# A change to a kernel

A Trainium2 kernel in Tile for eight cores. Each change is traced through the code before it is run; then its result is given, and at the end why.

## The inputs

From the reference program:

~~~python
D_MODEL = 1024
BATCH = 1
SEQ = 256
DEPTH = 1
MEM_LEN = 256
DIFF_HEADS = 4
DIFF_HEAD_DIM = 64
DIFF_WIDTH = DIFF_HEADS * 2 * DIFF_HEAD_DIM
MOBA_HEADS = 8
MOBA_HEAD_DIM = 64
MOBA_WIDTH = MOBA_HEADS * MOBA_HEAD_DIM
MIX_WIDTH = DIFF_WIDTH + MOBA_WIDTH
MOBA_BLOCK = 256
MOBA_TOPK = 3
Q_BLOCK = 128
ROPE_THETA = 500000.0
ROT_DIM = 64 // 4
MEM_HEADS = 4
MEM_HEAD_DIM = D_MODEL // MEM_HEADS
N_EXPERTS = 32
TOP_K = 4
D_FF = D_MODEL
SWIGLU_ALPHA = 1.702
SWIGLU_LIMIT = 7.0
LN_EPS = 1e-5
RMS_EPS = 1e-5
DEEPNORM_ALPHA = (2.0 * DEPTH) ** 0.25
DEEPNORM_BETA = (8.0 * DEPTH) ** -0.25
kernel_name = "hybrid_diffattn_moba_memxattn_moe_deepnorm"
~~~

The reference program's inputs, by name, type and shape, before any split over the cores:

~~~text
x: bfloat16 [1, 256, 1024]
mem: bfloat16 [1, 256, 1024]
w_in: bfloat16 [1, 1024, 3072]
diff_lambda_q1: bfloat16 [1, 64]
diff_lambda_k1: bfloat16 [1, 64]
diff_lambda_q2: bfloat16 [1, 64]
diff_lambda_k2: bfloat16 [1, 64]
diff_subln_g: bfloat16 [1, 128]
w_mix_out: bfloat16 [1, 1024, 1024]
ln1_g: bfloat16 [1, 1024]
ln1_b: bfloat16 [1, 1024]
mem_ln_g: bfloat16 [1024]
mem_ln_b: bfloat16 [1024]
w_mem_q: bfloat16 [1, 1024, 1024]
w_mem_kv: bfloat16 [1, 1024, 2048]
w_mem_o: bfloat16 [1, 1024, 1024]
ln2_g: bfloat16 [1, 1024]
ln2_b: bfloat16 [1, 1024]
w_router: bfloat16 [1, 1024, 32]
b_router: bfloat16 [1, 32]
w_mlp1: bfloat16 [1, 32, 1024, 2048]
b_mlp1: bfloat16 [1, 32, 2048]
w_mlp2: bfloat16 [1, 32, 1024, 1024]
b_mlp2: bfloat16 [1, 32, 1024]
ln3_g: bfloat16 [1, 1024]
ln3_b: bfloat16 [1, 1024]
~~~

## The kernel

This version passes the check below.

~~~python
import ml_dtypes
import numpy as np
import concourse.bass as bass
from concourse import mybir
BF = mybir.dt.bfloat16
F32 = mybir.dt.float32
OP = mybir.AluOpType
ACTF = mybir.ActivationFunctionType
AX = mybir.AxisListType
ET = mybir.EngineType
GROUPS = [list(range(8))]
ALPHA = 2.0 ** 0.25
LAMBDA_INIT = 0.2
SWIGLU_ALPHA = 1.702
SWIGLU_LIMIT = 7.0
CAP = 64
NWT = 21
NA = 7
GATES = {0: "msnd", 2: "oc0", 6: "mix", 11: "n1", 18: "xat", 21: "h2T", 22: "tiny"}
def input_shard_spec():
    every = ("core_a", "core_b", "hbm")
    pair = ("core_a", "core_b")
    return {
        "w_mlp1": (None, every, None, None),
        "b_mlp1": (None, every, None),
        "w_mlp2": (None, every, None, None),
        "b_mlp2": (None, every, None),
        "w_mem_q": (None, None, pair),
        "w_mem_o": (None, pair, None),
    }
def _bf(a):
    return np.ascontiguousarray(a).astype(ml_dtypes.bfloat16)
def _const_tables():
    eye = np.eye(128, dtype=np.float32)
    rot = np.zeros((128, 128), np.float32)
    for base in (0, 64):
        for i in range(8):
            rot[base + i, base + 8 + i] = -1.0
            rot[base + 8 + i, base + i] = 1.0
    tri = np.triu(np.ones((128, 128), np.float32), 1)
    asum = np.zeros((128, 32), np.float32)
    atok = np.zeros((128, 2, 32), np.float32)
    for r in range(8):
        for p in range(16):
            asum[r * 16 + p, (r % 2) * 16 + p] = 1.0
            for t in range(2):
                atok[r * 16 + p, t, t * 16 + p] = 1.0
    iota = np.tile(np.arange(CAP, dtype=np.float32), (128, 1))
    sel_e = np.zeros((128, 4, CAP), np.float32)
    for e in range(4):
        sel_e[e, e] = 1.0
    expand = np.zeros((128, 128), np.float32)
    for c in range(4):
        expand[c, c * 32:(c + 1) * 32] = 1.0
    expand_m = np.zeros((128, 128), np.float32)
    for c in range(4):
        expand_m[c, c::4] = 1.0
    early = np.stack([eye, rot.T, expand, expand_m], 1)
    late = np.concatenate([tri, asum, atok.reshape(128, 64), iota, sel_e.reshape(128, 4 * CAP)], axis=1)
    tables = []
    for pid in range(8):
        t = pid % 2
        diff = 1.0 if pid < 4 else 0.0
        qpos = t * 128 + np.arange(128)
        kpos = np.concatenate([t * 128 + np.arange(128), (1 - t) * 128 + np.arange(128)])
        mask = np.where(kpos[None, :] <= qpos[:, None], 0.0, -1e30).astype(np.float32)
        flags = np.tile(np.array([diff, 1.0 - diff], np.float32), (128, 1))
        selx = np.zeros((128, 2, 32), np.float32)
        for a in range(2):
            tt = t if a == 0 else 1 - t
            for p in range(16):
                selx[pid * 16 + p, a, tt * 16 + p] = 1.0
        tables.append(np.concatenate([mask, selx.reshape(128, 64), flags], axis=1))
    core = np.stack(tables)
    freq = 500000.0 ** (-np.arange(0, 16, 2, dtype=np.float64) / 16)
    rope = []
    for t in range(2):
        pos = np.concatenate([t * 128 + np.arange(128), (1 - t) * 128 + np.arange(128)])
        ang = freq[:, None] * pos[None, :]
        cs = np.tile(np.cos(ang), (2, 1))
        sn = np.tile(np.sin(ang), (2, 1))
        rope.append(np.concatenate([cs, sn], axis=1))
    blk = np.zeros((128, 128), np.float32)
    for i in range(128):
        blk[i, i % 32::32] = 1.0 / 1024
    blk_m = np.kron(np.eye(32), np.ones((4, 4))) / 1024
    blks = np.concatenate([blk, blk_m], axis=1).astype(np.float32)
    return _bf(early), _bf(core), _bf(late), np.stack(rope).astype(np.float32), blks
def kernel(tc, ins, outs):
    nc = tc.nc
    early_np, core_np, late_np, rope_np, blk_np = _const_tables()
    c_early = nc.inline_tensor(early_np, name="cearly")
    c_core = nc.inline_tensor(core_np, name="ccore")
    c_late = nc.inline_tensor(late_np, name="clate")
    c_rope = nc.inline_tensor(rope_np, name="crope")
    c_blk = nc.inline_tensor(blk_np, name="cblk")
    pid = nc.sync.partition_id()
    half = pid % 2
    kind = pid // 4
    group = (pid // 2) % 2
    head = pid // 2
    with (
        tc.sbuf_pool(name="cst", bufs=1) as cst,
        tc.sbuf_pool(name="wk", bufs=1) as wk,
        tc.psum_pool(name="ps", bufs=1) as ps,
    ):
        def psum1(shape, dtype=F32):
            return ps.tile(shape, dtype, name="p1", tag="p1", bufs=4)
        def psum2(shape, dtype=F32):
            return ps.tile(shape, dtype, name="p2", tag="p2", bufs=2)
        def xtile(shape, dtype, name):
            return wk.tile(shape, dtype, name=name, tag="x", bufs=4)
        def atile(shape, dtype, name):
            return wk.tile(shape, dtype, name=name, tag="a", bufs=NA)
        x = ins["x"][0]
        ce = cst.tile([128, 4, 128], BF, name="ce")
        memo = wk.tile([128, 256], BF, name="memo")
        xo = wk.tile([128, 256], BF, name="xo")
        xs = xtile([128, 2, 1024], BF, "xs")
        win = [xtile([128, 8, 256], BF, "win_q"), xtile([128, 8, 256], BF, "win_k"), atile([128, 8, 256], BF, "win_v")]
        cr = cst.tile([128, 512], F32, name="cr")
        cb = cst.tile([128, 256], F32, name="cb")
        cl = cst.tile([128, late_np.shape[1]], BF, name="cl")
        cc_ = cst.tile([128, core_np.shape[2]], BF, name="cc_")
        wmix = atile([128, 2, 1024], BF, "wmix")
        wkk = atile([128, 8, 256], BF, "wkk")
        wkvv = atile([128, 8, 256], BF, "wkvv")
        wq = atile([128, 8, 256], BF, "wq")
        wo = atile([128, 2, 1024], BF, "wo")
        w_in = ins["w_in"][0].rearrange("(k p) n -> p k n", p=128)
        w_kv = ins["w_mem_kv"][0].rearrange("(k p) n -> p k n", p=128)
        base = kind * 1536 + group * 256
        nc.scalar.dma_start(out=ce[:], in_=c_early[:, :, :])
        nc.scalar.dma_start(out=cb[:], in_=c_blk[:, :])
        tiny = cst.tile([1, 2], F32, name="tiny")
        nc.vector.memset(tiny[:], 0.0)
        nc.scalar.activation(tiny[:, 1:2], tiny[:, 0:1], ACTF.Exp)
        order = tc.manual_schedule()
        order.__enter__()
        warm = cst.tile([128, 512], BF, name="warm")
        nc.vector.memset(warm[:], 0.0)
        nc.vector.memset(cr[:, 0:256], 1.0)
        nc.vector.memset(cr[:, 256:512], 0.0)
        def fill(dst, n):
            for _ in range(n):
                nc.tensor.matmul(dst, warm[:, 0:128], warm[:, 0:dst.shape[-1]], start=True, stop=True)
        nc.sync.dma_start(out=xs[:, 0], in_=x[bass.ds(half * 128, 128), :])
        nc.sync.dma_start(out=xs[:, 1], in_=x[bass.ds(128 - half * 128, 128), :])
        nc.sync.dma_start(out=win[0][:], in_=w_in[:, :, bass.ds(base, 256)])
        nc.sync.dma_start(out=win[1][:], in_=w_in[:, :, bass.ds(base + 512, 256)])
        for r in (0, 64):
            nc.sync.dma_start(out=cr[r:r + 16, :], in_=c_rope[bass.ds(half, 1), :, :].rearrange("a p n -> p (a n)"))
        nc.sync.dma_start(out=cc_[:], in_=c_core[bass.ds(pid, 1), :, :].rearrange("a p n -> p (a n)"))
        nc.sync.dma_start(out=win[2][:], in_=w_in[:, :, bass.ds(base + 1024, 256)])
        nc.sync.dma_start(out=wmix[:], in_=ins["w_mix_out"][0][bass.ds(kind * 512 + group * 256, 256), :].rearrange("(s p) n -> p s n", s=2))
        nc.sync.dma_start(out=wkk[:], in_=w_kv[:, :, bass.ds(head * 256, 256)])
        nc.sync.dma_start(out=wkvv[:], in_=w_kv[:, :, bass.ds(head * 256 + 1024, 256)])
        nc.sync.dma_start(out=cl[:], in_=c_late[:, :])
        nc.sync.dma_start(out=wq[:], in_=ins["w_mem_q"][0].rearrange("(k p) n -> p k n", p=128))
        nc.sync.dma_start(out=wo[:], in_=ins["w_mem_o"][0].rearrange("(k p) n -> p k n", p=128))
        gpid = nc.gpsimd.partition_id()
        nc.gpsimd.dma_start(out=memo[:], in_=ins["mem"].rearrange("a (s q) (c f) -> s (a q c) f", s=8, c=4)[bass.ds(gpid, 1), :, :].rearrange("s q f -> (s q) f"))
        lnp = atile([4, 8, 256], BF, "lnp")
        for i, n in enumerate(("mem_ln_g", "mem_ln_b")):
            nc.gpsimd.dma_start(out=lnp[:, i], in_=ins[n].rearrange("(c f) -> c f", c=4))
        nhalf = cst.tile([128, 2], F32, name="nhalf")
        nc.gpsimd.memset(nhalf[:], -0.5)
        ones_r = cst.tile([1, 128], BF, name="ones_r")
        nc.gpsimd.memset(ones_r[:], 1.0)
        ones_f = cst.tile([1, 128], F32, name="ones_f")
        nc.gpsimd.memset(ones_f[:], 1.0)
        lrow = cst.tile([1, 5, 128], BF, name="lrow")
        for i, n in enumerate(("diff_lambda_q1", "diff_lambda_q2", "diff_lambda_k1", "diff_lambda_k2")):
            nc.gpsimd.dma_start(out=lrow[:, i, 0:64], in_=ins[n][:, :])
        nc.gpsimd.dma_start(out=lrow[:, 4], in_=ins["diff_subln_g"][:, :])
        wr = cst.tile([128, 8, 32], BF, name="wr")
        br = cst.tile([1, 32], BF, name="br")
        b1 = cst.tile([128, 2048], BF, name="b1")
        b2 = cst.tile([128, 1024], BF, name="b2")
        ones = cst.tile([128, 128], BF, name="ones")
        c4p = wk.tile([128, 2, 128], BF, name="c4p")
        ident = ce[:, 0]
        rotT = ce[:, 1]
        expand = ce[:, 2]
        expand_m = ce[:, 3]
        o = 0
        def take(n):
            nonlocal o
            a = cl[:, o:o + n]
            o += n
            return a
        tri = take(128)
        asum = take(32)
        atok = take(64).rearrange("p (a b) -> p a b", a=2)
        iota = take(CAP)
        sel_e = take(4 * CAP).rearrange("p (e s) -> p e s", e=4)
        mask = cc_[:, 0:256]
        vmask = cst.tile([128, 2, 128], BF, name="vmask")
        nc.gpsimd.memset(vmask[:], 1.0)
        selx = cc_[:, 256:320].rearrange("p (a b) -> p a b", a=2)
        cosT = cr[:, 0:256]
        sinT = cr[:, 256:512]
        blk = cb[:, 0:128]
        blk_m = cb[:, 128:256]
        lng = cst.tile([128, 8, 256], BF, name="lng")
        marks = {}
        def idle_fill(n):
            pf = psum1([128, 512])
            fill(pf[:], n)
        def norm_params(i):
            lp = psum1([128, 512])
            nc.tensor.matmul(lp[:], (expand_m if i == 0 else expand)[0:4], lnp[:, 2 * i:2 * i + 2], start=True, stop=True)
            nc.scalar.copy(lng[:, 2 * i:2 * i + 2].rearrange("p a f -> p (a f)"), lp[:])
        class Norm:
            def __init__(self, i, name, out_dtype=F32):
                self.i, self.name = i, name
                self.st = wk.tile([128, 2], F32, name=name + "_st")
                self.tot = wk.tile([128, 2], F32, name=name + "_tot")
                self.var = wk.tile([128, 1], F32, name=name + "_var")
                self.rstd = wk.tile([128, 1], F32, name=name + "_rstd")
                self.h = wk.tile([128, 256], out_dtype, name=name + "_h")
            def sums(self, psrc, resid):
                junk = wk.tile([128, 256], F32, name="junk", tag="m1", bufs=16)
                if psrc is None:
                    self.s = resid
                    nc.vector.tensor_reduce(self.st[:, 0:1], resid, AX.X, OP.add)
                else:
                    s = wk.tile([128, 256], F32, name="ns", tag="m1", bufs=16)
                    self.s = s[:]
                    nc.vector.scalar_tensor_tensor(self.s, resid, ALPHA, psrc, OP.mult, OP.add, accum_out=self.st[:, 0:1])
                nc.scalar.activation(junk[:], self.s, ACTF.Square, accum_out=self.st[:, 1:2])
            def stats(self):
                self.pst = psum1([128, 2])
                nc.tensor.matmul(self.pst[:], blk_m if self.i == 0 else blk, self.st[:], start=True, stop=True)
            def scale(self):
                nc.vector.tensor_copy(self.tot[:], self.pst[:])
                nc.vector.scalar_tensor_tensor(self.var[:], self.tot[:, 0:1], self.tot[:, 0:1], self.tot[:, 1:2], OP.mult, OP.subtract)
                nc.vector.tensor_scalar(self.var[:], self.var[:], -1.0, 1e-5, OP.mult, OP.add)
                nc.gpsimd.tensor_tensor(self.rstd[:], self.var[:], nhalf[:, 0:1], OP.pow)
            def center(self):
                self.cen = wk.tile([128, 256], F32, name="cen", tag="m1", bufs=16)
                nc.vector.scalar_tensor_tensor(self.cen[:], self.s, self.tot[:, 0:1], lng[:, 2 * self.i], OP.subtract, OP.mult)
            def finish(self):
                nc.vector.scalar_tensor_tensor(self.h[:], self.cen[:], self.rstd[:], lng[:, 2 * self.i + 1], OP.mult, OP.add)
            def split(self):
                self.hl = wk.tile([128, 2, 256], BF, name=self.name + "_hl")
                marks[self.name + "_hi"] = nc.vector.tensor_copy(self.hl[:, 0], self.h[:])
                nc.vector.tensor_tensor(self.hl[:, 1], self.h[:], self.hl[:, 0], OP.subtract)
            def transposes(self):
                self.tp = psum1([128, 4, 128], BF)
                for a in range(4):
                    nc.tensor.transpose(self.tp[:, a], self.hl[:, a // 2, (a % 2) * 128:(a % 2) * 128 + 128], ident)
        pw = psum1([128, 512])
        fill(pw[:], 9)
        n0 = Norm(0, "n0")
        xT = xtile([128, 8, 256], BF, "xT")
        for t in range(2):
            tp = psum1([128, 8, 128], BF)
            for k in range(8):
                nc.tensor.transpose(tp[:, k], xs[:, t, k * 128:(k + 1) * 128], ident)
            nc.vector.tensor_copy(xT[:, 0:4, t * 128:(t + 1) * 128], tp[:, 0:4])
            nc.scalar.copy(xT[:, 4:8, t * 128:(t + 1) * 128], tp[:, 4:8])
        qkr = wk.tile([128, 3, 256], BF, name="qkr")
        v3 = lambda ap: ap.rearrange("p (a b) -> p a b", a=2)
        pqs, prs = [], []
        def project(piece):
            pq = psum1([128, 256])
            pqs.append(pq)
            if piece == 0:
                fill(pq[:], 4)
                for i in range(2):
                    for k in range(8):
                        nc.tensor.matmul(pq[:, i * 128:(i + 1) * 128], win[0][:, k, i * 128:(i + 1) * 128], xT[:, k, 0:128], start=k == 0, stop=k == 7)
            else:
                i = piece - 1
                for k in range(8):
                    nc.tensor.matmul(pq[:], win[1][:, k, i * 128:(i + 1) * 128], xT[:, k, :], start=k == 0, stop=k == 7)
            qk = wk.tile([128, 256], BF, name="qk", bufs=2)
            nc.scalar.copy(qk[:], pq[:])
            return qk
        def rotate(piece, qk):
            pq = pqs[piece]
            if piece == 0:
                cs = cosT[:, 0:128].unsqueeze(1).to_broadcast([128, 2, 128])
                sn = sinT[:, 0:128].unsqueeze(1).to_broadcast([128, 2, 128])
            else:
                cs, sn = v3(cosT), v3(sinT)
            pr = psum2([128, 256])
            nc.tensor.matmul(pr[:], rotT, qk[:], start=True, stop=True)
            t1 = wk.tile([128, 256], F32, name="t1", tag="m1", bufs=16)
            t2 = wk.tile([128, 256], F32, name="t2", tag="m1", bufs=16)
            nc.vector.tensor_tensor(v3(t1[:]), v3(pq[:]), cs, OP.mult)
            nc.vector.tensor_tensor(v3(t2[:]), v3(pr[:]), sn, OP.mult)
            nc.vector.tensor_tensor(qkr[:, piece], t1[:], t2[:], OP.add)
        n0.sums(None, memo[:])
        norm_params(0)
        n0.stats()
        n0.scale()
        for i, n in enumerate(("ln1_g", "ln1_b", "ln2_g", "ln2_b", "ln3_g", "ln3_b")):
            nc.gpsimd.dma_start(out=lnp[:, 2 + i], in_=ins[n][0].rearrange("(c f) -> c f", c=4))
        n0.center()
        qk0 = project(0)
        qk1 = project(1)
        rotate(0, qk0)
        qk2 = project(2)
        n0.finish()
        n0.split()
        rotate(1, qk1)
        rotate(2, qk2)
        n0.transposes()
        msnd = wk.tile([128, 512], BF, name="msnd", tag="m1", bufs=16)
        marks["msnd"] = nc.scalar.copy(msnd[:], n0.tp[:].rearrange("f a m -> f (a m)"))
        mrcv = wk.tile([128, 8, 512], BF, name="mrcv", tag="mr")
        mix_rcv = wk.tile([128, 1024], BF, name="mix_rcv", tag="m2", bufs=6)
        hrcv = xtile([128, 8, 256], BF, "hrcv")
        xat_rcv = wk.tile([128, 1024], BF, name="xat_rcv", tag="m2", bufs=6)
        ccm = tc.collective(replica_groups=GROUPS, shared_outs=[mrcv[:], mix_rcv[:], hrcv[:], xat_rcv[:]], sems=4)
        cc = ccm.__enter__()
        inc = cc.remote_dma_broadcast_einops(mrcv[:], msnd[:], remote_sem=cc.sems[0], repeat="R f e -> S f R e")
        cc.wait_inc(cc.sems[0], inc, acquire=[mrcv[:]])
        pv = psum1([128, 4, 128])
        def values(t):
            for k in range(8):
                nc.tensor.matmul(pv[:, 2 * t:2 * t + 2], xT[:, k, t * 128:(t + 1) * 128], win[2][:, k], start=k == 0, stop=k == 7)
        scs = []
        def scores(i):
            sc = psum2([128, 2, 512])
            scs.append(sc)
            for c in range(2):
                nc.tensor.matmul(sc[:, c, 0:256], ident, mask, start=True, stop=False, skip_group_check=True)
            for c in range(2):
                rows = slice(64 * c, 64 * c + 64)
                nc.tensor.matmul(sc[:, c, 0:256], qkr[rows, 0, i * 128:(i + 1) * 128], qkr[rows, 1 + i], start=False, stop=True, skip_group_check=True)
        values(0)
        scores(0)
        scores(1)
        values(1)
        mx = wk.tile([128, 2, 2], F32, name="mx")
        nmx = wk.tile([128, 2, 2], F32, name="nmx")
        pe = wk.tile([128, 4, 256], BF, name="pe", tag="m2", bufs=6)
        ss = wk.tile([128, 2, 2], F32, name="ss")
        aT = wk.tile([128, 4, 2, 128], BF, name="aT", tag="m2", bufs=6)
        vf = wk.tile([128, 4, 128], BF, name="vf", tag="m1", bufs=16)
        v = [wk.tile([128, 4, 128], BF, name=f"v{c}", tag="m1", bufs=16) for c in range(2)]
        for i in range(2):
            nc.vector.tensor_reduce(mx[:, i], scs[i][:, :, 0:256], AX.X, OP.max)
            nc.vector.tensor_scalar(nmx[:, i], mx[:, i], -0.125, None, OP.mult)
            for c in range(2):
                nc.scalar.activation(pe[:, 2 * i + c], scs[i][:, c, 0:256], ACTF.Exp, bias=nmx[:, i, c:c + 1], scale=0.125, accum_out=ss[:, i, c:c + 1])
        nc.scalar.copy(vf[:], pv[:])
        for i in range(2):
            ap = psum1([128, 4, 128], BF)
            for c in range(2):
                for t in range(2):
                    nc.tensor.transpose(ap[:, 2 * c + t], pe[:, 2 * i + c, t * 128:(t + 1) * 128], ident)
            nc.vector.tensor_copy(aT[:, 2 * i:2 * i + 2].rearrange("p a b c -> p (a b) c"), ap[:])
        flg = cst.tile([128, 2], F32, name="flg")
        nc.vector.tensor_copy(flg[:], cc_[:, 320:322])
        for c in range(2):
            nc.vector.tensor_copy(vmask[:, c, 64 - 64 * c:128 - 64 * c], cc_[:, 320:321].to_broadcast([128, 64]))
        nc.vector.tensor_tensor(v[0][:], vf[:], vmask[:, 0].unsqueeze(1).to_broadcast([128, 4, 128]), OP.mult)
        nc.gpsimd.tensor_tensor(v[1][:], vf[:], vmask[:, 1].unsqueeze(1).to_broadcast([128, 4, 128]), OP.mult)
        lprod = cst.tile([1, 2, 64], F32, name="lprod")
        nc.vector.tensor_tensor(lprod[:], lrow[:, 0:2, 0:64], lrow[:, 2:4, 0:64], OP.mult)
        lsum = cst.tile([1, 2], F32, name="lsum")
        nc.vector.tensor_reduce(lsum[:], lprod[:], AX.X, OP.add)
        lexp = cst.tile([1, 2], F32, name="lexp")
        nc.scalar.activation(lexp[:], lsum[:], ACTF.Exp)
        neglam = cst.tile([1, 1], F32, name="neglam")
        nc.vector.tensor_tensor(neglam[:], lexp[:, 1:2], lexp[:, 0:1], OP.subtract)
        nc.vector.tensor_scalar(neglam[:], neglam[:], -LAMBDA_INIT, None, OP.add)
        lps = psum1([128, 1])
        nc.tensor.matmul(lps[:], ones_f[:], neglam[:], start=True, stop=True)
        sgp = psum1([128, 128])
        nc.tensor.matmul(sgp[:], ones_r[:], lrow[:, 4], start=True, stop=True)
        coef = cst.tile([128, 1], F32, name="coef")
        nc.vector.tensor_scalar(coef[:], lps[:], flg[:, 0:1], flg[:, 1:2], OP.mult, OP.add)
        isd8 = cst.tile([128, 1], F32, name="isd8")
        nc.vector.tensor_scalar(isd8[:], flg[:, 0:1], 1.0 - LAMBDA_INIT, None, OP.mult)
        sgv = cst.tile([128, 128], F32, name="sgv")
        nc.vector.tensor_scalar(sgv[:], sgp[:], isd8[:], flg[:, 1:2], OP.mult, OP.add)
        rs = wk.tile([128, 2, 2], F32, name="rs")
        nc.vector.reciprocal(rs[:], ss[:])
        nc.vector.tensor_scalar(rs[:, :, 1], rs[:, :, 1], coef[:], None, OP.mult)
        ob = wk.tile([128, 2, 128], F32, name="ob", tag="m1", bufs=16)
        oc = wk.tile([128, 2, 128], F32, name="oc", tag="m1", bufs=16)
        sq = wk.tile([128, 2, 128], F32, name="sq", tag="m1", bufs=16)
        ssq = wk.tile([128, 2], F32, name="ssq")
        for i in range(2):
            po = psum1([128, 2, 128])
            for c in range(2):
                for t in range(2):
                    nc.tensor.matmul(po[:, c], aT[:, 2 * i + c, t], v[c][:, 2 * t + i], start=t == 0, stop=t == 1)
            nc.vector.tensor_scalar(ob[:, i], po[:, 1], rs[:, i, 1:2], None, OP.mult)
            marks[f"oc{i}"] = nc.vector.scalar_tensor_tensor(oc[:, i], po[:, 0], rs[:, i, 0:1], ob[:, i], OP.mult, OP.add)
            nc.scalar.activation(sq[:, i], oc[:, i], ACTF.Square, accum_out=ssq[:, i:i + 1])
        idle_fill(6)
        nc.vector.tensor_scalar(ssq[:], ssq[:], 1.0 / 128, 1e-5, OP.mult, OP.add)
        rr = wk.tile([128, 2], F32, name="rr")
        nc.gpsimd.tensor_tensor(rr[:], ssq[:], nhalf[:], OP.pow)
        nc.vector.tensor_scalar(rr[:], rr[:], flg[:, 0:1], flg[:, 1:2], OP.mult, OP.add)
        on = wk.tile([128, 2, 128], BF, name="on")
        otp = psum1([128, 2, 128], BF)
        oT = wk.tile([128, 2, 128], BF, name="oT")
        for i in range(2):
            nc.vector.scalar_tensor_tensor(on[:, i], oc[:, i], rr[:, i:i + 1], sgv[:], OP.mult, OP.mult)
            nc.tensor.transpose(otp[:, i], on[:, i], ident)
        nc.vector.tensor_copy(oT[:], otp[:])
        def project_and_send(lhs, w, name):
            pm = psum2([128, 2, 512])
            for n in range(2):
                for t in range(2):
                    nc.tensor.matmul(pm[:, n], lhs[:, t], w[:, t, n * 512:(n + 1) * 512], start=t == 0, stop=t == 1)
            snd = wk.tile([128, 1024], BF, name=name + "_snd", tag="m2", bufs=6)
            nc.scalar.copy(snd[:, 0:512], pm[:, 0])
            marks[name] = nc.vector.tensor_copy(snd[:, 512:1024], pm[:, 1])
            return snd
        def exchange_rows(cc, sem, rcv, snd):
            inc = cc.remote_dma_broadcast_einops(rcv[:], snd[:], remote_sem=sem, rearrange="R (S p) f -> S (R p) f")
            cc.wait_inc(sem, inc, acquire=[rcv[:]])
        def reduce_received(rcv):
            pm2 = psum1([128, 256])
            for c in range(4):
                nc.tensor.matmul(pm2[32 * c:32 * c + 32, :], asum, rcv[:, c * 256:(c + 1) * 256], start=True, stop=True)
            return pm2
        mix_snd = project_and_send(oT, wmix, "mix")
        exchange_rows(cc, cc.sems[1], mix_rcv, mix_snd)
        pxo = psum1([128, 256])
        for c in range(4):
            for a in range(2):
                nc.tensor.matmul(pxo[32 * c:32 * c + 32, :], selx[:, a], xs[:, a, c * 256:(c + 1) * 256], start=a == 0, stop=a == 1)
        nc.scalar.copy(xo[:], pxo[:])
        mview = mrcv[:].rearrange("f r (l u m c) -> f l u c r m", l=2, u=2, c=4)
        kT = wk.tile([128, 2, 256], F32, name="kT", tag="m2", bufs=6)
        mhi = xtile([128, 8, 256], BF, "mhi")
        for u in range(2):
            nc.vector.tensor_copy(mhi[:, 4 * u:4 * u + 4].rearrange("f c (r m) -> f c r m", r=8), mview[:, 0, u])
        pks = [None, None]
        def keys(d, ks):
            if ks[0] == 0:
                pks[d] = psum1([128, 256])
            pk = pks[d]
            for k in ks:
                for a in range(2):
                    nc.tensor.matmul(pk[:].rearrange("p (r m) -> p r m", r=8), wkk[:, k, d * 128:(d + 1) * 128],
                                     mview[:, a, k % 2, k // 2], start=k + a == 0, stop=k + a == 8)
            if ks[-1] == 7:
                nc.vector.tensor_copy(kT[:, d], pk[:])
        keys(0, range(8))
        pmix = reduce_received(mix_rcv)
        n1 = Norm(1, "n1")
        n1.sums(pmix[:], xo[:])
        norm_params(1)
        keys(1, range(4))
        n1.stats()
        n1.scale()
        n1.center()
        keys(1, range(4, 8))
        n1.finish()
        n1.split()
        n1.transposes()
        hsnd = xtile([128, 8, 256], BF, "hsnd")
        hsv = hsnd[:].rearrange("f (h t) (q p) -> f t h q p", t=2, p=16)
        tpv = n1.tp[:].rearrange("f a (c t p) -> f t (a c) p", c=4, t=2)
        nc.scalar.copy(hsv[:, 1, 0:3], tpv[:, 1].unsqueeze(1).to_broadcast([128, 3, 16, 16]))
        nc.vector.tensor_copy(hsv[:, 0], tpv[:, 0].unsqueeze(1).to_broadcast([128, 4, 16, 16]))
        marks["n1"] = nc.vector.tensor_copy(hsv[:, 1, 3:4], tpv[:, 1].unsqueeze(1).to_broadcast([128, 1, 16, 16]))
        inc = cc.remote_dma_broadcast_einops(hrcv[:], hsnd[:], remote_sem=cc.sems[2], rearrange="R f S e -> S f R e")
        cc.wait_inc(cc.sems[2], inc, acquire=[hrcv[:]])
        nc.gpsimd.dma_start(out=wr[:], in_=ins["w_router"][0].rearrange("(k p) n -> p k n", p=128))
        nc.gpsimd.dma_start(out=br[:], in_=ins["b_router"][:, :])
        nc.gpsimd.memset(ones[:], 1.0)
        nc.gpsimd.memset(c4p[:], 0.0)
        nc.gpsimd.memset(b1[:], 0.0)
        nc.gpsimd.dma_start(out=b1[0:4, :], in_=ins["b_mlp1"][0])
        nc.gpsimd.memset(b2[:], 0.0)
        nc.gpsimd.dma_start(out=b2[0:4, :], in_=ins["b_mlp2"][0])
        pvm = psum2([128, 2, 256])
        vm = wk.tile([128, 2, 256], BF, name="vm", tag="m1", bufs=16)
        for t in range(2):
            for k in range(8):
                nc.tensor.matmul(pvm[:, t], mhi[:, (k % 2) * 4 + k // 2, t * 128:(t + 1) * 128], wkvv[:, k], start=k == 0, stop=k == 7)
        nc.scalar.copy(vm[:], pvm[:])
        norm_params(2)
        norm_params(3)
        hrv = hrcv[:].rearrange("f r (l u c p) -> f l u c r p", l=2, u=2, c=4)
        qT = wk.tile([128, 2, 128], F32, name="qT", tag="m1", bufs=16)
        psm = psum2([128, 256])
        for d in range(2):
            pqm = psum1([128, 128])
            if d == 0:
                fill(pqm[:], 10)
            n = 0
            for k in range(8):
                for a in range(2):
                    nc.tensor.matmul(pqm[:].rearrange("p (r q) -> p r q", r=8), wq[:, k, d * 128:(d + 1) * 128], hrv[:, a, k % 2, k // 2],
                                     start=n == 0, stop=n == 15)
                    n += 1
            nc.vector.tensor_copy(qT[:, d], pqm[:])
        for d in range(2):
            nc.tensor.matmul(psm[:], qT[:, d], kT[:, d], start=d == 0, stop=d == 1)
        mmx = wk.tile([128, 1], F32, name="mmx")
        nc.vector.tensor_reduce(mmx[:], psm[:], AX.X, OP.max)
        nc.vector.tensor_scalar(mmx[:], mmx[:], -0.0625, None, OP.mult)
        mp = wk.tile([128, 256], F32, name="mp", tag="m1", bufs=16)
        msum = wk.tile([128, 1], F32, name="msum")
        nc.scalar.activation(mp[:], psm[:], ACTF.Exp, bias=mmx[:], scale=0.0625, accum_out=msum[:])
        nc.vector.reciprocal(msum[:], msum[:])
        mpn = wk.tile([128, 256], BF, name="mpn")
        nc.vector.tensor_scalar(mpn[:], mp[:], msum[:], None, OP.mult)
        idle_fill(6)
        mtp = psum1([128, 2, 128], BF)
        for t in range(2):
            nc.tensor.transpose(mtp[:, t], mpn[:, t * 128:(t + 1) * 128], ident)
        mpT = wk.tile([128, 2, 128], BF, name="mpT")
        nc.vector.tensor_copy(mpT[:], mtp[:])
        pom = psum1([128, 2, 128])
        for d in range(2):
            for t in range(2):
                nc.tensor.matmul(pom[:, d], vm[:, t, d * 128:(d + 1) * 128], mpT[:, t], start=t == 0, stop=t == 1)
        omT = wk.tile([128, 2, 128], BF, name="omT")
        nc.vector.tensor_copy(omT[:], pom[:])
        xat_snd = project_and_send(omT, wo, "xat")
        exchange_rows(cc, cc.sems[3], xat_rcv, xat_snd)
        ccm.__exit__(None, None, None)
        pxa = reduce_received(xat_rcv)
        n2 = Norm(2, "n2")
        n2.sums(pxa[:], n1.h[:])
        n2.stats()
        n2.scale()
        n2.center()
        n2.finish()
        n2.split()
        h2a = xtile([128, 8, 256], BF, "h2a")
        c4 = wk.tile([128, 2, 4], F32, name="c4")
        yrcv = [wk.tile([128, 2, 256], BF, name="yrcv", tag="m1", bufs=16) for _ in range(4)]
        oall = xtile([128, 8, 256], BF, "oall")
        ccm = tc.collective(replica_groups=GROUPS, shared_outs=[h2a[:], c4[:], *(y[:] for y in yrcv), oall[:]], sems=8)
        cc = ccm.__enter__()
        inc = cc.remote_dma_broadcast_einops(h2a[:], n2.hl[:, 0], remote_sem=cc.sems[0],
                                             repeat="R (x p) f -> S (R p) x f", sizes={"x": 8})
        cc.wait_inc(cc.sems[0], inc, acquire=[h2a[:]])
        n2.transposes()
        h2T = wk.tile([128, 4, 128], BF, name="h2T", tag="m1", bufs=16)
        nc.scalar.copy(h2T[:, 0:2], n2.tp[:, 0:2])
        marks["h2T"] = nc.vector.tensor_copy(h2T[:, 2:4], n2.tp[:, 2:4])
        plg = psum1([32, 32])
        n = 0
        for a in range(2):
            for k in range(8):
                nc.tensor.matmul(plg[:], h2T[:, 2 * a + k % 2, (k // 2) * 32:(k // 2) * 32 + 32], wr[:, k], start=n == 0, stop=False)
                n += 1
        nc.tensor.matmul(plg[:], ones_r[:, 0:32], br[:], start=False, stop=True)
        lg = wk.tile([32, 32], F32, name="lg")
        nc.vector.tensor_copy(lg[:], plg[:])
        top = wk.tile([32, 8], F32, name="top")
        nc.vector.max(top[:], lg[:])
        ntop = wk.tile([32, 1], F32, name="ntop")
        nc.vector.tensor_scalar(ntop[:], top[:, 0:1], -1.0, None, OP.mult)
        el = wk.tile([32, 32], F32, name="el")
        nc.scalar.activation(el[:], lg[:], ACTF.Exp, bias=ntop[:])
        marks["tiny"] = nc.scalar.activation(tiny[:, 1:2], tiny[:, 0:1], ACTF.Sigmoid)
        em = wk.tile([32, 32], F32, name="em")
        es = wk.tile([32, 1], F32, name="es")
        nc.vector.scalar_tensor_tensor(em[:], lg[:], top[:, 3:4], el[:], OP.is_ge, OP.mult, accum_out=es[:])
        nc.vector.reciprocal(es[:], es[:])
        cw = wk.tile([32, 32], F32, name="cw")
        marks["cw"] = nc.vector.tensor_scalar(cw[:], em[:], es[:], None, OP.mult)
        inc = cc.remote_dma_broadcast_einops(c4[:], cw[:], remote_sem=cc.sems[1],
                                             rearrange="R (t p) (S e) -> S (R p) t e", sizes={"t": 2, "e": 4})
        cc.wait_inc(cc.sems[1], inc, acquire=[c4[:]])
        idle_fill(9)
        sel = wk.tile([128, 2, 4], BF, name="sel")
        marks["sel"] = nc.vector.tensor_scalar(sel[:], c4[:], 0.0, None, OP.is_gt)
        ppos = psum1([128, 2, 4])
        nc.tensor.matmul(ppos[:, 0], tri, sel[:, 0], start=True, stop=True)
        nc.tensor.matmul(ppos[:, 1], ones[:], sel[:, 0], start=True, stop=False)
        nc.tensor.matmul(ppos[:, 1], tri, sel[:, 1], start=False, stop=True)
        off = wk.tile([128, 2, 4], F32, name="off")
        nc.vector.tensor_scalar(off[:], c4[:], 0.0, 4096.0, OP.is_le, OP.mult)
        pos = wk.tile([128, 8], F32, name="pos")
        nc.vector.tensor_tensor(pos[:], ppos[:].rearrange("p a b -> p (a b)"), off[:].rearrange("p a b -> p (a b)"), OP.add)
        smat = wk.tile([128, 8, CAP], BF, name="smat", tag="m1", bufs=16)
        nc.vector.tensor_tensor(smat[:], iota.unsqueeze(1).to_broadcast([128, 8, CAP]),
                                pos[:].unsqueeze(2).to_broadcast([128, 8, CAP]), OP.is_equal)
        xg = xtile([128, 8, 256], BF, "xg")
        for kp in range(4):
            pxg = psum1([128, 2, 256])
            for kk in range(2):
                k = kp * 2 + kk
                for t in range(2):
                    nc.tensor.matmul(pxg[:, kk], h2a[:, (k // 2) * 2 + t, (k % 2) * 128:(k % 2) * 128 + 128],
                                     smat[:, t * 4:t * 4 + 4].rearrange("p e s -> p (e s)"), start=t == 0, stop=t == 1)
            (nc.vector.tensor_copy if kp % 2 == 0 else nc.scalar.copy)(xg[:, 2 * kp:2 * kp + 2], pxg[:])
        chunk = 0
        twin = []
        def load(src):
            nonlocal chunk
            pos_ = chunk % (NWT + NA + 2)
            if pos_ < NWT:
                wt = wk.tile([128, 8, 256], BF, name="wt", tag="wt", bufs=NWT)[:]
            elif pos_ < NWT + NA:
                wt = atile([128, 8, 256], BF, "wta")[:]
            else:
                if pos_ == NWT + NA:
                    twin.append(wk.tile([128, 2, 8, 256], BF, name="wtm", tag="mr"))
                wt = twin[-1][:, pos_ - NWT - NA]
            d = nc.sync.dma_start(out=wt, in_=src)
            if chunk in GATES:
                m = marks[GATES[chunk]]
                tc.add_manual_dep(d.ins, m.ins.name, mybir.DependencyInfo(mybir.DependencyClass.Sync, mybir.DependencyReason.DATA),
                                  reason="loads behind the exchange")
            chunk += 1
            return wt
        acts = []
        swT = wk.tile([128, 6, 128], BF, name="swT")
        for e in range(4):
            w1 = ins["w_mlp1"][0, e].rearrange("(k p) n -> p k n", p=128)
            hg = psum1([128, 8, CAP])
            hlin = psum1([128, 8, CAP])
            xge = xg[:, :, e * CAP:(e + 1) * CAP]
            for j in range(8):
                wt = load(w1[:, :, j * 256:(j + 1) * 256])
                for g, dst in ((0, hg), (1, hlin)):
                    for k in range(8):
                        nc.tensor.matmul(dst[:, j], wt[:, k, g::2], xge[:, k], start=k == 0, stop=False)
                    nc.tensor.matmul(dst[:, j], b1[:, j * 256 + g:(j + 1) * 256:2], sel_e[:, e], start=False, stop=True)
            if e == 0:
                nc.vector.tensor_copy(c4p[:, :, 0:4], c4[:])
                swt = wk.tile([128, 8, CAP], BF, name="swt", tag="m1", bufs=16)
                nc.vector.tensor_tensor(swt[:], smat[:], c4[:].rearrange("p a b -> p (a b)").unsqueeze(2).to_broadcast([128, 8, CAP]), OP.mult)
                swp = psum2([128, 6, 128], BF)
                for t in range(2):
                    for pr_ in range(2):
                        nc.tensor.transpose(swp[:, pr_ * 2 + t], swt[:, t * 4 + 2 * pr_:t * 4 + 2 * pr_ + 2].rearrange("p e s -> p (e s)"), ident)
                    nc.tensor.transpose(swp[:, 4 + t], c4p[:, t], ident)
                nc.vector.tensor_copy(swT[:], swp[:])
            gm = wk.tile([128, 8, CAP], BF, name="gm", tag="m1", bufs=16)
            nc.vector.tensor_scalar(gm[:], hg[:], SWIGLU_LIMIT, None, OP.min)
            sgm = wk.tile([128, 8, CAP], BF, name="sgm", tag="m1", bufs=16)
            nc.scalar.activation(sgm[:], gm[:], ACTF.Sigmoid, scale=SWIGLU_ALPHA)
            lm = wk.tile([128, 8, CAP], BF, name="lm", tag="m1", bufs=16)
            nc.vector.tensor_scalar(lm[:], hlin[:], SWIGLU_LIMIT, -SWIGLU_LIMIT, OP.min, OP.max)
            gs = wk.tile([128, 8, CAP], BF, name="gs", tag="m1", bufs=16)
            nc.vector.tensor_tensor(gs[:], gm[:], sgm[:], OP.mult)
            act = wk.tile([128, 8, CAP], BF, name=f"act{e}")
            nc.vector.scalar_tensor_tensor(act[:].rearrange("p a b -> p (a b)"), lm[:].rearrange("p a b -> p (a b)"), 1.0,
                                           gs[:].rearrange("p a b -> p (a b)"), OP.add, OP.mult)
            acts.append(act)
        pfin = psum2([128, 256])
        def w2_chunk(n, e):
            return load(ins["w_mlp2"][0, e].rearrange("(k p) n -> p k n", p=128)[:, :, n * 256:(n + 1) * 256])
        def w2_step(yp, e, wt, j):
            rows = slice(64 * (e % 2), 64 * (e % 2) + 64)
            nc.tensor.matmul(yp[rows, e // 2], acts[e][:, j], wt[:, j], start=j == 0, stop=j == 7)
        def second_layers(n, pair, yp, ysb):
            if n == 3 and pair == 1:
                for e in (2, 3):
                    wt = w2_chunk(n, e)
                    for j in range(8):
                        w2_step(yp, e, wt, j)
            else:
                wts = [w2_chunk(n, 2 * pair + i) for i in range(2)]
                for j in range(8):
                    for i in range(2):
                        w2_step(yp, 2 * pair + i, wts[i], j)
            nc.vector.tensor_copy(ysb[:, pair, 0:128], yp[:, pair, 0:128])
            nc.scalar.copy(ysb[:, pair, 128:256], yp[:, pair, 128:256])
        def scatter_first(n, ysb):
            py = [psum1([128, 256]) for _ in range(2)]
            for t in range(2):
                nc.tensor.matmul(py[t][:], swT[:, 4 + t], b2[:, n * 256:(n + 1) * 256], start=True, stop=False)
                nc.tensor.matmul(py[t][:], swT[:, t], ysb[:, 0], start=False, stop=False)
            return py
        def scatter_second(n, ysb, py):
            ysnd = wk.tile([128, 2, 256], BF, name="ysnd", tag="m1", bufs=16)
            for t in range(2):
                nc.tensor.matmul(py[t][:], swT[:, 2 + t], ysb[:, 1], start=False, stop=True)
                (nc.vector.tensor_copy if t == 0 else nc.scalar.copy)(ysnd[:, t], py[t][:])
            inc = cc.remote_dma_broadcast_einops(yrcv[n][:], ysnd[:], remote_sem=cc.sems[2 + n],
                                                 rearrange="R (S p) t f -> S (R p) t f")
            cc.wait_inc(cc.sems[2 + n], inc, acquire=[yrcv[n][:]])
        def total(n):
            for t in range(2):
                nc.tensor.matmul(pfin[32 * n:32 * n + 32, :], atok[:, t], yrcv[n][:, t], start=t == 0, stop=t == 1)
        prev = None
        for n in range(4):
            yp = psum1([128, 2, 256])
            ysb = wk.tile([128, 2, 256], BF, name="ysb", tag="m1", bufs=16)
            second_layers(n, 0, yp, ysb)
            if n > 0:
                scatter_second(*prev)
            if n == 3:
                py = scatter_first(n, ysb)
            second_layers(n, 1, yp, ysb)
            if n < 3:
                py = scatter_first(n, ysb)
            prev = (n, ysb, py)
        scatter_second(*prev)
        for n in range(4):
            total(n)
        n3 = Norm(3, "n3", BF)
        n3.sums(pfin[:], n2.h[:])
        n3.stats()
        n3.scale()
        n3.center()
        n3.finish()
        dst = outs[0][0].rearrange("(t q) (c f) -> q c t f", t=2, c=4)
        src = oall[:].rearrange("q (c t) f -> q c t f", t=2)
        for i in range(2):
            inc = cc.remote_dma_broadcast_einops(oall[:, 4 * i:4 * i + 4], n3.h[64 * i:64 * i + 64], remote_sem=cc.sems[6 + i],
                                                 repeat="R (x p) f -> S (R p) x f", sizes={"x": 4})
            cc.wait_inc(cc.sems[6 + i], inc, acquire=[oall[:, 4 * i:4 * i + 4]])
        ccm.__exit__(None, None, None)
        for i in range(2):
            for c in range(2 * i, 2 * i + 2):
                (nc.sync if c % 2 == 0 else nc.scalar).dma_start(out=dst[:, c], in_=src[:, c])
        order.__exit__(None, None, None)
~~~

## The check

Each version is built for the chip and then run in the instruction-level simulator with its race detector on. The run must end, and the outputs must be finite and agree with the reference within bounds. A version can fail by a data race, a semaphore race, a deadlock, NaN or inf, wrong values, a read of memory that it has not written, or a refusal by the build. The simulator fills memory that was never written with NaN and refuses most reads of bytes that still belong to an earlier tile. Tile gives a tile its slot at its first write; tiles of one tag take their slots in the order in which the code first writes them, while other ready work may be reordered; a deadlock over slots is found when the kernel is built.

## Change 1, to the kernel above

~~~diff
--- before.py
+++ after.py
@@ -569,7 +569,7 @@
         inc = cc.remote_dma_broadcast_einops(c4[:], cw[:], remote_sem=cc.sems[1],
                                              rearrange="R (t p) (S e) -> S (R p) t e", sizes={"t": 2, "e": 4})
         cc.wait_inc(cc.sems[1], inc, acquire=[c4[:]])
-        idle_fill(9)
+        idle_fill(7)
         sel = wk.tile([128, 2, 4], BF, name="sel")
         marks["sel"] = nc.vector.tensor_scalar(sel[:], c4[:], 0.0, None, OP.is_gt)
         ppos = psum1([128, 2, 4])
@@ -592,10 +592,22 @@
                     nc.tensor.matmul(pxg[:, kk], h2a[:, (k // 2) * 2 + t, (k % 2) * 128:(k % 2) * 128 + 128],
                                      smat[:, t * 4:t * 4 + 4].rearrange("p e s -> p (e s)"), start=t == 0, stop=t == 1)
             (nc.vector.tensor_copy if kp % 2 == 0 else nc.scalar.copy)(xg[:, 2 * kp:2 * kp + 2], pxg[:])
+        ptot = psum1([128, 4])
+        for t in range(2):
+            nc.tensor.matmul(ptot[:], ones[:], sel[:, t], start=t == 0, stop=t == 1)
+        most = wk.tile([128, 1], F32, name="most")
+        nc.vector.tensor_reduce(most[:], ptot[:], AX.X, OP.max)
+        over = wk.tile([128, 1], mybir.dt.int32, name="over")
+        nc.vector.tensor_scalar(over[:], most[:], CAP + 0.5, None, OP.is_gt)
         chunk = 0
         twin = []
-        def load(src):
+        def load(src, spare=None):
             nonlocal chunk
+            if spare:
+                wt = spare.pop(0)
+                spare.append(wt)
+                nc.sync.dma_start(out=wt[:], in_=src)
+                return wt
             pos_ = chunk % (NWT + NA + 2)
             if pos_ < NWT:
                 wt = wk.tile([128, 8, 256], BF, name="wt", tag="wt", bufs=NWT)[:]
@@ -612,64 +624,104 @@
                                   reason="loads behind the exchange")
             chunk += 1
             return wt
-        acts = []
-        swT = wk.tile([128, 6, 128], BF, name="swT")
-        for e in range(4):
-            w1 = ins["w_mlp1"][0, e].rearrange("(k p) n -> p k n", p=128)
-            hg = psum1([128, 8, CAP])
-            hlin = psum1([128, 8, CAP])
-            xge = xg[:, :, e * CAP:(e + 1) * CAP]
+        def w1_chunk(e, j, spare=None):
+            return load(ins["w_mlp1"][0, e].rearrange("(k p) n -> p k n", p=128)[:, :, j * 256:(j + 1) * 256], spare)
+        def w2_chunk(n, e, spare=None):
+            return load(ins["w_mlp2"][0, e].rearrange("(k p) n -> p k n", p=128)[:, :, n * 256:(n + 1) * 256], spare)
+        def scratch(shape, dtype=BF):
+            return wk.tile(shape, dtype, name="scr", tag="m1", bufs=16)
+        def expert_scratch():
+            return (psum1([128, 8, CAP]), psum1([128, 8, CAP]), *(scratch([128, 8, CAP]) for _ in range(4)))
+        def slot_weights(sm, swT, swt, swp):
+            nc.vector.tensor_tensor(swt[:], sm[:], c4[:].rearrange("p a b -> p (a b)").unsqueeze(2).to_broadcast([128, 8, CAP]), OP.mult)
+            for t in range(2):
+                for pr_ in range(2):
+                    nc.tensor.transpose(swp[:, pr_ * 2 + t], swt[:, t * 4 + 2 * pr_:t * 4 + 2 * pr_ + 2].rearrange("p e s -> p (e s)"), ident)
+            nc.vector.tensor_copy(swT[:, 0:4], swp[:])
+        def first_layer(e, xin, act, scr, spare=None, between=None):
+            hg, hlin, gm, sgm, lm, gs = scr
+            xge = xin[:, :, e * CAP:(e + 1) * CAP]
             for j in range(8):
-                wt = load(w1[:, :, j * 256:(j + 1) * 256])
+                wt = w1_chunk(e, j, spare)
                 for g, dst in ((0, hg), (1, hlin)):
                     for k in range(8):
                         nc.tensor.matmul(dst[:, j], wt[:, k, g::2], xge[:, k], start=k == 0, stop=False)
                     nc.tensor.matmul(dst[:, j], b1[:, j * 256 + g:(j + 1) * 256:2], sel_e[:, e], start=False, stop=True)
-            if e == 0:
-                nc.vector.tensor_copy(c4p[:, :, 0:4], c4[:])
-                swt = wk.tile([128, 8, CAP], BF, name="swt", tag="m1", bufs=16)
-                nc.vector.tensor_tensor(swt[:], smat[:], c4[:].rearrange("p a b -> p (a b)").unsqueeze(2).to_broadcast([128, 8, CAP]), OP.mult)
-                swp = psum2([128, 6, 128], BF)
-                for t in range(2):
-                    for pr_ in range(2):
-                        nc.tensor.transpose(swp[:, pr_ * 2 + t], swt[:, t * 4 + 2 * pr_:t * 4 + 2 * pr_ + 2].rearrange("p e s -> p (e s)"), ident)
-                    nc.tensor.transpose(swp[:, 4 + t], c4p[:, t], ident)
-                nc.vector.tensor_copy(swT[:], swp[:])
-            gm = wk.tile([128, 8, CAP], BF, name="gm", tag="m1", bufs=16)
+            if between is not None:
+                between()
             nc.vector.tensor_scalar(gm[:], hg[:], SWIGLU_LIMIT, None, OP.min)
-            sgm = wk.tile([128, 8, CAP], BF, name="sgm", tag="m1", bufs=16)
             nc.scalar.activation(sgm[:], gm[:], ACTF.Sigmoid, scale=SWIGLU_ALPHA)
-            lm = wk.tile([128, 8, CAP], BF, name="lm", tag="m1", bufs=16)
             nc.vector.tensor_scalar(lm[:], hlin[:], SWIGLU_LIMIT, -SWIGLU_LIMIT, OP.min, OP.max)
-            gs = wk.tile([128, 8, CAP], BF, name="gs", tag="m1", bufs=16)
             nc.vector.tensor_tensor(gs[:], gm[:], sgm[:], OP.mult)
-            act = wk.tile([128, 8, CAP], BF, name=f"act{e}")
             nc.vector.scalar_tensor_tensor(act[:].rearrange("p a b -> p (a b)"), lm[:].rearrange("p a b -> p (a b)"), 1.0,
                                            gs[:].rearrange("p a b -> p (a b)"), OP.add, OP.mult)
-            acts.append(act)
+        def w2_step(dst, e, act, wt, j):
+            rows = slice(64 * (e % 2), 64 * (e % 2) + 64)
+            nc.tensor.matmul(dst[rows], act[:, j], wt[:, j], start=j == 0, stop=j == 7)
+        acts = [wk.tile([128, 8, CAP], BF, name=f"act{e}") for e in range(4)]
+        swT = wk.tile([128, 4, 128], BF, name="swT")
+        cwT = wk.tile([128, 2, 128], BF, name="cwT")
+        def all_weights():
+            slot_weights(smat, swT, scratch([128, 8, CAP]), psum2([128, 4, 128], BF))
+            nc.vector.tensor_copy(c4p[:, :, 0:4], c4[:])
+            cwp = psum2([128, 2, 128], BF)
+            for t in range(2):
+                nc.tensor.transpose(cwp[:, t], c4p[:, t], ident)
+            nc.scalar.copy(cwT[:], cwp[:])
+        for e in range(4):
+            first_layer(e, xg, acts[e], expert_scratch(), between=all_weights if e == 0 else None)
+        w2_tiles = {(n, e): w2_chunk(n, e) for n in range(4) for e in range(4)}
+        yover = atile([128, 2, 1024], BF, "yover")
+        nc.gpsimd.memset(yover[:], 0.0)
+        is_over = nc.values_load(over[0:1, 0:1], min_val=0, max_val=1)
+        with tc.If(is_over > 0):
+            yacc = wk.tile([128, 2, 1024], F32, name="yacc", tag="mr")
+            nc.gpsimd.memset(yacc[:], 0.0)
+            scr = expert_scratch()
+            spares = [wk.tile([128, 8, 256], BF, name="wt", tag="wt", bufs=NWT) for _ in range(3)]
+            sm, swt, yo = scratch([128, 8, CAP]), scratch([128, 8, CAP]), scratch([128, 256])
+            ao = [scratch([128, 8, CAP]) for _ in range(2)]
+            swO = scratch([128, 4, 128])
+            xover = xtile([128, 8, 256], BF, "xover")
+            swp, pm = psum2([128, 4, 128], BF), psum1([128, 256])
+            yp = psum1([128, 256])
+            for r in range(1, 256 // CAP):
+                nc.vector.tensor_scalar(pos[:], pos[:], float(-CAP), None, OP.add)
+                nc.vector.tensor_tensor(sm[:], iota.unsqueeze(1).to_broadcast([128, 8, CAP]),
+                                        pos[:].unsqueeze(2).to_broadcast([128, 8, CAP]), OP.is_equal)
+                slot_weights(sm, swO, swt, swp)
+                for k in range(8):
+                    for t in range(2):
+                        nc.tensor.matmul(pm[:], h2a[:, (k // 2) * 2 + t, (k % 2) * 128:(k % 2) * 128 + 128],
+                                         sm[:, t * 4:t * 4 + 4].rearrange("p e s -> p (e s)"), start=t == 0, stop=t == 1)
+                    nc.vector.tensor_copy(xover[:, k], pm[:])
+                for pair in range(2):
+                    for i in range(2):
+                        first_layer(2 * pair + i, xover, ao[i], scr, spare=spares)
+                    for n in range(4):
+                        cols = slice(n * 256, (n + 1) * 256)
+                        for i in range(2):
+                            wt = w2_chunk(n, 2 * pair + i, spare=spares)
+                            for j in range(8):
+                                w2_step(yp, i, ao[i], wt, j)
+                        nc.vector.tensor_copy(yo[:], yp[:])
+                        for t in range(2):
+                            nc.tensor.matmul(pm[:], swO[:, 2 * pair + t], yo[:], start=True, stop=True)
+                            nc.vector.tensor_tensor(yacc[:, t, cols], yacc[:, t, cols], pm[:], OP.add)
+            nc.vector.tensor_copy(yover[:], yacc[:])
         pfin = psum2([128, 256])
-        def w2_chunk(n, e):
-            return load(ins["w_mlp2"][0, e].rearrange("(k p) n -> p k n", p=128)[:, :, n * 256:(n + 1) * 256])
-        def w2_step(yp, e, wt, j):
-            rows = slice(64 * (e % 2), 64 * (e % 2) + 64)
-            nc.tensor.matmul(yp[rows, e // 2], acts[e][:, j], wt[:, j], start=j == 0, stop=j == 7)
         def second_layers(n, pair, yp, ysb):
-            if n == 3 and pair == 1:
-                for e in (2, 3):
-                    wt = w2_chunk(n, e)
-                    for j in range(8):
-                        w2_step(yp, e, wt, j)
-            else:
-                wts = [w2_chunk(n, 2 * pair + i) for i in range(2)]
-                for j in range(8):
-                    for i in range(2):
-                        w2_step(yp, 2 * pair + i, wts[i], j)
+            es = (2 * pair, 2 * pair + 1)
+            steps = [(j, e) for j in range(8) for e in es] if (n, pair) != (3, 1) else [(j, e) for e in es for j in range(8)]
+            for j, e in steps:
+                w2_step(yp[:, pair], e, acts[e], w2_tiles[n, e], j)
             nc.vector.tensor_copy(ysb[:, pair, 0:128], yp[:, pair, 0:128])
             nc.scalar.copy(ysb[:, pair, 128:256], yp[:, pair, 128:256])
         def scatter_first(n, ysb):
             py = [psum1([128, 256]) for _ in range(2)]
             for t in range(2):
-                nc.tensor.matmul(py[t][:], swT[:, 4 + t], b2[:, n * 256:(n + 1) * 256], start=True, stop=False)
+                nc.tensor.matmul(py[t][:], cwT[:, t], b2[:, n * 256:(n + 1) * 256], start=True, stop=False)
+                nc.tensor.matmul(py[t][:], ident, yover[:, t, n * 256:(n + 1) * 256], start=False, stop=False)
                 nc.tensor.matmul(py[t][:], swT[:, t], ysb[:, 0], start=False, stop=False)
             return py
         def scatter_second(n, ysb, py):
~~~

### Trace

1. The diff in order.
   - `idle_fill(9)` becomes `idle_fill(7)`: fewer warm matmuls into one `p1` tile.
   - New `ptot` (`p1`), `most` (F32), `over` (int32): a flag for any expert with more than 64 tokens.
   - `load` gains `spare`, which cycles given tiles and leaves `chunk` alone.
   - The first layer becomes `first_layer`; `swT` shrinks to four blocks and `cwT` takes the other two.
   - All 16 w2 chunks are loaded into `w2_tiles` before the second layers.
   - New `yover` (tag `a`), `values_load`, and a `tc.If` that runs rounds 1 to 3 using tags `mr`, `p1`, `p2`, `wt`, `m1`, `x`.
   - `second_layers` reads `w2_tiles`; `scatter_first` adds `ident` times `yover`.

2. `idle_fill(7)` writes one tile that nobody reads, each matmul with `start=True`. Two fewer remove no wait. Closed.

3. Flag. `ptot[:]` is F32 [128,4], summed over t=0 (`start`) and t=1 (`stop`) from `ones` (memset on GpSimd to 1.0) and `sel` (written by the `is_gt` line). `tensor_reduce` takes one PSUM input into `most`. `over` gets 1 or 0 against 64.5, which is exact in int32. TensorE writes PSUM and VectorE reads it, both legal. Every partition holds the same total, so `over[0:1, 0:1]` is sound and lies within the stated bounds 0 and 1.

4. Does preloading all w2 chunks wrap the ring onto tiles still needed? w1 takes chunks 0 to 31: 0–20 in tag `wt`, 21–27 in `a`, 28 and 29 in `mr`, 30 and 31 as `wt` allocations 21 and 22. w2 takes chunks 32 to 47. Chunk 32 has `pos_` 2 and is allocation 23; chunk 40 has `pos_` 10; chunk 47 has `pos_` 17 and is allocation 38. So w2 holds 16 of 21 slots. The other five belong to w1 chunks, including 30 and 31, all finished once e=3 ends. No w2 load needs the release of another w2 tile, and each release comes from a first-layer matmul earlier on TensorE. The three `spares` are allocations 39 to 41, and 16 + 3 = 19 fits in 21. No cycle.

5. Other tags at the branch.
   - `a`: the seven initial tiles are dead and the seven `wta` tiles end with w1 chunks 21–27. `yover` is 2·1024·2 = 4096 bytes, the slot size.
   - `mr`: one slot. `twm` ends with w1 chunk 29. `yacc` is 2·1024·4 = 8192 bytes, equal to `twm`.
   - `x`: four slots. `h2a`, `oall`, `xover` make three; `xg`, `hrcv`, `mhi` and `hsnd` had their last readers earlier.
   - `m1`: sixteen. `yrcv` takes 4; the branch takes gm, sgm, lm, gs, sm, swt, yo, two `ao` and swO, which is 10. Total 14; each is at most 1024 bytes.
   - `p1`: four. `pm`, `hg`, `hlin`, `yp` are exactly four; e=3's pair was already read by VectorE. No fifth `p1` tile is written inside.
   - `p2`: two. `swp` in the branch, `pfin` later. In `all_weights`, swp and cwp use both and are copied out.

6. SBUF total. Tagged: 21·4096 + 7·4096 + 8192 + 4·4096 + 16·1024 + 6·2048 = 167936. Constants add about 21.8 KB and untagged work tiles about 20.5 KB, giving about 210,200 of about 212,800 bytes. Change: `swT` −512, `cwT` +512, `most` and `over` at 32 padded bytes each, so +64. The slack covers that.

7. Main path values. `first_layer` keeps the statement order of the old loop, and `between` runs `all_weights` at the same point for e=0. `swT[:, 0:4]` takes blocks `pr_*2+t`; `scatter_first` reads `swT[:, t]` and `scatter_second` reads `swT[:, 2 + t]`, unchanged. `cwT[:, t]` comes from `c4p[:, t]`, zeroed earlier with columns 0 to 3 filled before the transpose. `w2_step(yp[:, pair], e, ...)` writes rows 64·(e%2), the same region as `yp[rows, e // 2]`. The pair's two groups lie in different quadrants, and the Trainium skill's PSUM page gives separate accumulation state for each quadrant of a bank, so interleaving them is safe.

8. `yover`: is it written when the branch is skipped? `nc.gpsimd.memset(yover[:], 0.0)` stands before the If and covers all 2·1024 columns. When taken, `tensor_copy(yover[:], yacc[:])` follows. In `scatter_first` it enters between a `start=True` and a later `stop=True`, as ident.T @ yover: tokens on partitions, columns n·256. The shape matches `py`.

9. Branch, r=1: `pos` drops by 64, so ranks 64–127 match `iota`; r=2 covers 128–191; r=3 covers 192–255. Unselected tokens at 4096 or more never reach 63. `smat` was made before `pos` changed and is not rebuilt. `xover[:, k]` is [128,256] from M=128, N=256, and all eight k are written before reading.

10. Branch weights. Trip 0 of `spares` uses tile 0, trip 1 tile 1, trip 3 tile 0 again; the DMA overwrites it after the j=0 matmuls, an access-history dependency that Tile orders. Each first use is preceded by a full DMA. `load` returns the tile, and both `wt[:, k, g::2]` and `wt[:, j]` index it properly.

11. Branch outputs. `yp` rows 0–63 and 64–127 are both written by i=0 and 1 before `yo` copies it. `swO[:, 2 * pair + t]` carries rows e-pair×slot, matching `yo`. `yacc`, zeroed by GpSimd in SBUF, adds one PSUM input; VectorE permits one. Empty slots carry finite bias outputs times weight zero.

12. Could a peer that skips the branch damage a core inside it? Peers write `yrcv` and `oall`, listed in `shared_outs` and still live; the branch tiles take other slots. No collective wait stands inside the If, so a core taking it only arrives later. How `values_load` and If lower under the manual schedule is not printed.

13. Weighing: no fault follows from the printed lines. The riskiest new accesses are the branch's tiles, with `p1` exactly full; they close because `xover` fits in `x` beside `h2a` and `oall`, and no fifth `p1` tile is written before the branch ends. The residual risk is the unseen lowering of the conditional inside an open collective. The forecast is a pass.

Verdict before the run: it passes the check (chance of passing: 75 in 100).

### Result

The version passed the check.

## Why change 1 passed

A near version deadlocked:

~~~text
concourse.bass_interp.DeadlockException: Deadlock detected!
Tile sm_1548 (needed by I-1544, BassTileConditionalBlock from kernel.py::679) is waiting for a slot of tag 'm1' of pool 'wk' (bufs=16); only 4 of that tag's slots are held (by yrcv_690, yrcv_691, yrcv_692, yrcv_693), but this control-flow block can't start until as many are free as its body uses.
If the tiles on a line above must be live at the same time, raise bufs= for their tag or give some of them another tag.
Core 0, ins I-4446, InstMatmult from kernel.py::662 deadlocked waiting for instruction I-1544, BassTileConditionalBlock from kernel.py::679 to start in instruction I-4446
[cut]
~~~

From that version to this one (the hunks that bear on the fault; 2 others are left out):

~~~diff
--- before.py
+++ after.py
@@ -602,9 +602,10 @@
         chunk = 0
         twin = []
-        def load(src, spare=False):
+        def load(src, spare=None):
             nonlocal chunk
             if spare:
-                wt = wk.tile([128, 8, 256], BF, name="wt", tag="wt", bufs=NWT)[:]
-                nc.sync.dma_start(out=wt, in_=src)
+                wt = spare.pop(0)
+                spare.append(wt)
+                nc.sync.dma_start(out=wt[:], in_=src)
                 return wt
             pos_ = chunk % (NWT + NA + 2)
@@ -624,19 +625,20 @@
             chunk += 1
             return wt
-        def w1_chunk(e, j, spare=False):
+        def w1_chunk(e, j, spare=None):
             return load(ins["w_mlp1"][0, e].rearrange("(k p) n -> p k n", p=128)[:, :, j * 256:(j + 1) * 256], spare)
-        def w2_chunk(n, e, spare=False):
+        def w2_chunk(n, e, spare=None):
             return load(ins["w_mlp2"][0, e].rearrange("(k p) n -> p k n", p=128)[:, :, n * 256:(n + 1) * 256], spare)
-        def slot_weights(sm, swT):
-            swt = wk.tile([128, 8, CAP], BF, name="swt", tag="m1", bufs=16)
+        def scratch(shape, dtype=BF):
+            return wk.tile(shape, dtype, name="scr", tag="m1", bufs=16)
+        def expert_scratch():
+            return (psum1([128, 8, CAP]), psum1([128, 8, CAP]), *(scratch([128, 8, CAP]) for _ in range(4)))
+        def slot_weights(sm, swT, swt, swp):
             nc.vector.tensor_tensor(swt[:], sm[:], c4[:].rearrange("p a b -> p (a b)").unsqueeze(2).to_broadcast([128, 8, CAP]), OP.mult)
-            swp = psum2([128, 4, 128], BF)
             for t in range(2):
                 for pr_ in range(2):
                     nc.tensor.transpose(swp[:, pr_ * 2 + t], swt[:, t * 4 + 2 * pr_:t * 4 + 2 * pr_ + 2].rearrange("p e s -> p (e s)"), ident)
             nc.vector.tensor_copy(swT[:, 0:4], swp[:])
-        def first_layer(e, xin, act, spare=False, between=None):
-            hg = psum1([128, 8, CAP])
-            hlin = psum1([128, 8, CAP])
+        def first_layer(e, xin, act, scr, spare=None, between=None):
+            hg, hlin, gm, sgm, lm, gs = scr
             xge = xin[:, :, e * CAP:(e + 1) * CAP]
             for j in range(8):
@@ -648,11 +650,7 @@
             if between is not None:
                 between()
-            gm = wk.tile([128, 8, CAP], BF, name="gm", tag="m1", bufs=16)
             nc.vector.tensor_scalar(gm[:], hg[:], SWIGLU_LIMIT, None, OP.min)
-            sgm = wk.tile([128, 8, CAP], BF, name="sgm", tag="m1", bufs=16)
             nc.scalar.activation(sgm[:], gm[:], ACTF.Sigmoid, scale=SWIGLU_ALPHA)
-            lm = wk.tile([128, 8, CAP], BF, name="lm", tag="m1", bufs=16)
             nc.vector.tensor_scalar(lm[:], hlin[:], SWIGLU_LIMIT, -SWIGLU_LIMIT, OP.min, OP.max)
-            gs = wk.tile([128, 8, CAP], BF, name="gs", tag="m1", bufs=16)
             nc.vector.tensor_tensor(gs[:], gm[:], sgm[:], OP.mult)
             nc.vector.scalar_tensor_tensor(act[:].rearrange("p a b -> p (a b)"), lm[:].rearrange("p a b -> p (a b)"), 1.0,
@@ -680,35 +678,35 @@
             yacc = wk.tile([128, 2, 1024], F32, name="yacc", tag="mr")
             nc.gpsimd.memset(yacc[:], 0.0)
+            scr = expert_scratch()
+            spares = [wk.tile([128, 8, 256], BF, name="wt", tag="wt", bufs=NWT) for _ in range(3)]
+            sm, swt, yo = scratch([128, 8, CAP]), scratch([128, 8, CAP]), scratch([128, 256])
+            ao = [scratch([128, 8, CAP]) for _ in range(2)]
+            swO = scratch([128, 4, 128])
+            xover = xtile([128, 8, 256], BF, "xover")
+            swp, pm = psum2([128, 4, 128], BF), psum1([128, 256])
+            yp = psum1([128, 256])
             for r in range(1, 256 // CAP):
                 nc.vector.tensor_scalar(pos[:], pos[:], float(-CAP), None, OP.add)
-                sm = wk.tile([128, 8, CAP], BF, name="sm", tag="m1", bufs=16)
                 nc.vector.tensor_tensor(sm[:], iota.unsqueeze(1).to_broadcast([128, 8, CAP]),
                                         pos[:].unsqueeze(2).to_broadcast([128, 8, CAP]), OP.is_equal)
-                swO = wk.tile([128, 4, 128], BF, name="swO", tag="m1", bufs=16)
-                slot_weights(sm, swO)
-                xo_ = xtile([128, 8, 256], BF, "xgo")
+                slot_weights(sm, swO, swt, swp)
                 for k in range(8):
-                    pxg = psum1([128, 256])
                     for t in range(2):
-                        nc.tensor.matmul(pxg[:], h2a[:, (k // 2) * 2 + t, (k % 2) * 128:(k % 2) * 128 + 128],
+                        nc.tensor.matmul(pm[:], h2a[:, (k // 2) * 2 + t, (k % 2) * 128:(k % 2) * 128 + 128],
                                          sm[:, t * 4:t * 4 + 4].rearrange("p e s -> p (e s)"), start=t == 0, stop=t == 1)
-                    nc.vector.tensor_copy(xo_[:, k], pxg[:])
+                    nc.vector.tensor_copy(xover[:, k], pm[:])
                 for pair in range(2):
-                    ao = [wk.tile([128, 8, CAP], BF, name="ao", tag="m1", bufs=16) for _ in range(2)]
                     for i in range(2):
-                        first_layer(2 * pair + i, xo_, ao[i], spare=True)
+                        first_layer(2 * pair + i, xover, ao[i], scr, spare=spares)
                     for n in range(4):
-                        yp = psum1([128, 256])
+                        cols = slice(n * 256, (n + 1) * 256)
                         for i in range(2):
-                            wt = w2_chunk(n, 2 * pair + i, spare=True)
+                            wt = w2_chunk(n, 2 * pair + i, spare=spares)
                             for j in range(8):
-                                w2_step(yp[:], i, ao[i], wt, j)
-                        yo = wk.tile([128, 256], BF, name="yo", tag="m1", bufs=16)
+                                w2_step(yp, i, ao[i], wt, j)
                         nc.vector.tensor_copy(yo[:], yp[:])
                         for t in range(2):
-                            pyo = psum1([128, 256])
-                            nc.tensor.matmul(pyo[:], swO[:, 2 * pair + t], yo[:], start=True, stop=True)
-                            cols = slice(n * 256, (n + 1) * 256)
-                            nc.vector.tensor_tensor(yacc[:, t, cols], yacc[:, t, cols], pyo[:], OP.add)
+                            nc.tensor.matmul(pm[:], swO[:, 2 * pair + t], yo[:], start=True, stop=True)
+                            nc.vector.tensor_tensor(yacc[:, t, cols], yacc[:, t, cols], pm[:], OP.add)
             nc.vector.tensor_copy(yover[:], yacc[:])
         pfin = psum2([128, 256])
~~~

The place most likely to break is the slot demand of the `tc.If(is_over > 0):` block. The message states the rule: the block "can't start until as many are free as its body uses". Demand is therefore counted over the whole body, not over what is live at once.

In the near version the three rounds allocated `m1` tiles in the loops. Each round took `sm`, `swO`, `swt`, four `ao`, sixteen tiles from four `first_layer` calls and eight `yo`: 31 per round, 93 over three. `yrcv` held 4 of 16 slots, so only 12 could ever be free. The block never started, and a TensorE matmul waited behind it.

This version allocates before `for r in range(1, 256 // CAP):` and reuses: four in `scr = expert_scratch()`, then `sm, swt, yo`, two `ao` and `swO`, ten in all, within 12. The same move bounds the demand on the other tags. `p1` needs `hg`, `hlin`, `pm`, `yp`, four of four; `p2` one; `x` one, beside `h2a`, `oall`; `wt` three `spares`, cycled by `spare.pop(0)` and `spare.append(wt)`, beside 16 w2 tiles of 21. The message names only `m1`; whether another tag would also have blocked the near version is not shown.

On a chip. No chip run of this version is shown, and a pass in the simulator leaves that open.

The trace in hindsight. The forecast was right. Step 5 decided it: ten branch tiles plus four `yrcv` is 14 of 16, and `p1` exactly four. It counted tiles without stating that the block needs its whole body's slots free before it starts; because each tile is now allocated once, the count is the same. Step 4's ring positions and its 16 + 3 = 19 hold on recount.

Step 5 is false in one name: "`twm` ends with w1 chunk 29" and "equal to `twm`"; the tile is `wtm`. Its 8192 bytes are right.

Step 12 left the lowering of `values_load` and the If open. The pass settles that this build and simulation accept them; the printed lines do not show whether any core entered the branch.

To carry over. When a `tc.If` body allocates pool tiles inside unrolled Python loops, and tiles of the same tag that the body does not use stay live across the block, count every allocation of that tag over the whole body and compare it with the slots those tiles leave.
